# A change to a kernel

A Trainium2 kernel in raw Bass. Each change is traced through the code before it is run; then its result is given, and at the end why.

## The inputs

From the reference program:

~~~python
D_MODEL = 1024
BATCH = 1
SEQ = 256
DEPTH = 2
GRID_W = 64
CTX_LEN = 256
HEAD_DIM = 64
ROPE_THETA = 10000.0
EPS = 1e-6
NEG_INF = -1e30
Q_BLOCK = 128
POOL_GROUPS = 4
POOL_GROUP_DIM = 64
POOL_DIM = POOL_GROUPS * POOL_GROUP_DIM
POOL_WINDOWS = (2, 4, 8, 16)
B_Q_HEADS = 12
B_KV_HEADS = 4
D_IN_EVEN = POOL_DIM + (B_Q_HEADS + 2 * B_KV_HEADS) * HEAD_DIM
D_MIX_EVEN = POOL_DIM + B_Q_HEADS * HEAD_DIM
C_Q_HEADS = 16
C_KV_HEADS = 4
WINDOW = 128
D_IN_ODD = (C_Q_HEADS + 2 * C_KV_HEADS) * HEAD_DIM
D_MIX_ODD = C_Q_HEADS * HEAD_DIM
PEER_HEADS = 8
PEER_NKEYS = 128
PEER_N_EXPERTS = PEER_NKEYS * PEER_NKEYS
PEER_DKEY = 256
PEER_TOPK = 16
PEER_CHUNK = 128
N_EVEN = (DEPTH + 1) // 2
N_ODD = DEPTH // 2
kernel_name = "hybrid_pool_gqa_swa_peer_dit"
_drawn_inputs = setup_inputs
def setup_inputs(seed: int = 0) -> dict:
    key = jax.random.key(seed)
    ks = jax.random.split(key, 24)
    D = D_MODEL
    nrm = jax.random.normal
    f32 = jnp.float32
    return {
        "x": nrm(ks[0], (BATCH, SEQ, D), f32),
        "c": nrm(ks[1], (BATCH, D), f32),
        "ctx": nrm(ks[2], (BATCH, CTX_LEN, D), f32),
        "c_ctx": nrm(ks[3], (D,), f32),
        "ada_w": nrm(ks[4], (DEPTH, D, 6 * D), f32) * (0.5 * D ** -0.5),
        "ada_b": nrm(ks[5], (DEPTH, 6 * D), f32) * 0.02,
        "norm1_g": 1.0 + 0.05 * nrm(ks[6], (DEPTH, D), f32),
        "norm2_g": 1.0 + 0.05 * nrm(ks[7], (DEPTH, D), f32),
        "final_g": 1.0 + 0.05 * nrm(ks[8], (D,), f32),
        "e_w_in": nrm(ks[9], (N_EVEN, D, D_IN_EVEN), f32) * D ** -0.5,
        "e_q_norm_g": 1.0 + 0.05 * nrm(ks[10], (N_EVEN, HEAD_DIM), f32),
        "e_k_norm_g": 1.0 + 0.05 * nrm(ks[11], (N_EVEN, HEAD_DIM), f32),
        "e_pool_w": nrm(ks[12], (N_EVEN, POOL_GROUPS, POOL_GROUP_DIM, POOL_GROUP_DIM), f32) * POOL_GROUP_DIM ** -0.5,
        "e_pool_scale": 1.0 + 0.1 * nrm(ks[13], (N_EVEN, POOL_DIM), f32),
        "e_w_out": nrm(ks[14], (N_EVEN, D_MIX_EVEN, D), f32) * D_MIX_EVEN ** -0.5,
        "o_w_in": nrm(ks[15], (N_ODD, D, D_IN_ODD), f32) * D ** -0.5,
        "o_sink": nrm(ks[16], (N_ODD, C_Q_HEADS), f32) * 0.5,
        "o_w_out": nrm(ks[17], (N_ODD, D_MIX_ODD, D), f32) * D_MIX_ODD ** -0.5,
        "p_w_q": nrm(ks[18], (DEPTH, D, PEER_HEADS * PEER_DKEY), f32) * D ** -0.5,
        "p_keys1": nrm(ks[19], (DEPTH, PEER_NKEYS, PEER_DKEY // 2), f32) * (PEER_DKEY // 2) ** -0.5,
        "p_keys2": nrm(ks[20], (DEPTH, PEER_NKEYS, PEER_DKEY // 2), f32) * (PEER_DKEY // 2) ** -0.5,
        "p_u": nrm(ks[21], (DEPTH, PEER_N_EXPERTS, D), f32) * D ** -0.5,
        "p_v": nrm(ks[22], (DEPTH, PEER_N_EXPERTS, D), f32),
    }
def setup_inputs(seed=0):
    import zlib
    import numpy as np
    out = dict(_drawn_inputs(seed))
    spreads = {}
    factors = {'e_q_norm_g': 3.848, 'e_k_norm_g': 4.708, 'o_sink': 32.169}
    for name, (base, spread) in spreads.items():
        noise = np.random.default_rng([zlib.crc32(name.encode()), seed]).standard_normal(out[name].shape)
        drawn = base * np.exp(spread * noise) if base else spread * noise
        out[name] = jnp.asarray(drawn.astype(out[name].dtype))
    for name, factor in factors.items():
        out[name] = (out[name] * factor).astype(out[name].dtype)
    return out
~~~

## The kernel

This version passes the check below. Parts that the changes do not touch are left out, as marked.

~~~python
from contextlib import ExitStack
import concourse.bass as bass
from concourse import mybir
F32 = mybir.dt.float32
U32 = mybir.dt.uint32
I32 = mybir.dt.int32
ALU = mybir.AluOpType
ACT = mybir.ActivationFunctionType
AX = mybir.AxisListType
P = 128
D = 1024
KC = D // P
DEPTH = 2
LAT, CTX, PART = 0, 1, 2
HD = 64
NKV = 4
QH = (12, 16)
QOFF = (256, 0)
# ... lines 19 to 28 stand in the diff
NKEYS = 128
NEXP = NKEYS * NKEYS
NU = NV = 8
STEPS1 = 129
# ... lines 33 to 38 left out
SH1, SC1, G1, SH2, SC2, G2 = range(6)
HALVES = 12
PAIR01 = 9
ORDER = ((2, 3, 0, 1), (0, 1))
def units(l):
    return [(tt, h) for tt in range(2) for h in range(0, QH[l], 2)]
def att_close(l, st, lo, n, between):
    s = [("attA", l, st, lo), ("attA", l, st, lo + 1), ("attM", l, st, lo), ("attM", l, st, lo + 1), ("attR", l, st, lo)]
    for i in range(lo, n):
        s += [("attA", l, st, i + 2)] if i + 2 < n else []
        s += [("attB", l, st, i)]
        s += [("attC", l, st, i - 1)] if i > lo else []
        s += [("attM", l, st, i + 2)] if i + 2 < n else []
        s += [("attR", l, st, i + 1)] if i + 1 < n else []
        s += [("attV", l, st, i - 1)] if i > lo else []
        s += between.get(i, [])
    return s + [("attC", l, st, n - 1), ("attV", l, st, n - 1)]
def att_wide(f, l, st, start, lo, hi):
    for i in range(lo, hi):
        n = start + i - lo
        f.setdefault(n + 3, []).append(("attV", l, st, i))
        f.setdefault(n + 2, []).extend([("attR", l, st, i), ("attB", l, st, i), ("attC", l, st, i)])
        f.setdefault(n + 1, []).append(("attM", l, st, i))
        f.setdefault(n, []).append(("attA", l, st, i))
def choices(l, tile):
    pairs = [(h, h + 1) for h in range(0, PH, 2)]
    return [(0,), (1,)] + pairs[1:] if tile == ORDER[l][0] else pairs
def choice(l, tile, h):
    return ("topk", l, tile, next(heads for heads in choices(l, tile) if h in heads))
def choose(f, l, tile, heads, steps):
    for n, item in zip(steps, [("topk", l, tile, heads, p) for p in range(3)] + [("ixT", l, tile, heads), ("ixD", l, tile, heads)]):
        f.setdefault(n, []).append(item)
def put(f, n, *items):
    f.setdefault(n, []).extend(items)
def out_blocks(f, l, tiles, start):
    for c in range(D // CW):
        put(f, start + 2 * c, ("out", l, tiles, c))
        put(f, start + 2 * c + 1, ("outD", l, tiles, c))
# ... lines 77 to 87 left out
                s += fills.get(n, [])
                n += 1
    return s + [("experts_end", l)]
# ... lines 91 to 102 stand in the diff
    choose(f, l, t, (2, 3), steps)
def front0():
    ctx = (2, 3)
    s = [("prep",), ("ada", 0, 0, 2), ("adaT", 0, 0, 2), ("adaD", 0, 0, 2)]
    s += [("normA", 0, 1, 2), ("normA", 0, 1, 3), ("normB", 0, 1, 2), ("normB", 0, 1, 3)]
    s += [("ada", 0, 2, 2), ("adaT", 0, 2, 2), ("adaD", 0, 2, 2)]
    s += [("hT", 0, 1, ctx), ("in", 0, 2, ctx), ("ada", 0, 4, 2)]
    s += [("rope", 0, t, "k", p) for t in ctx for p in range(2)]
# ... lines 111 to 171 stand in the diff
    choose(f, 0, 1, (4, 5), (93, 94, 96, 97, 98))
    choose(f, 0, 1, (6, 7), (104, 105, 106, 107, 108))
    put(f, 73, ("normA", 1, 1, 2), ("normA", 1, 1, 3))
# ... lines 175 to 181 left out
    for n, c in zip((103, 105, 107), (2, 0, 1)):
        put(f, n, ("in", 1, c, (0,)))
    put(f, 110, ("rope", 1, 0, "qk", 1))
# ... lines 185 to 198 stand in the diff
def fills1():
    first, second = (0,), (1,)
    f = {}
# ... lines 202 to 215 left out
    for heads, n in zip(((6, 7), (0, 1), (2, 3), (4, 5)), (24, 25, 27, 29)):
# ... lines 217 to 224 left out
SCHEDULE = front0() + gather_stages(0, fills0()) + front1() + gather_stages(1, fills1()) + [("normA", 1, 3, 1), ("normB", 1, 3, 1)]
AT = {s: i for i, s in enumerate(SCHEDULE)}
# ... lines 227 to 232 left out
KV1 = ("in", 1, 2, (1,))
# ... lines 234 to 243 left out
        elif k in ("ada", "in", "poolA", "poolB"):
# ... lines 245 to 280 left out
def work_banks():
    banks, before, user, freed = {}, {}, {}, {b: (-1, b) for b in range(4)}
    for n, (name, eng, place, release, count) in enumerate(WORK):
        free = sorted((x for x in range(4) if freed[x][0] <= place), key=lambda x: (name[0] == "ixT" and x < 2, freed[x]))
        b = (0, 1) if count == PAIR01 else tuple(free[:count])
        assert all(x in free for x in b) and len(b) == min(count, 2), name
        banks[name] = b
        before[name] = sorted({user[x] for x in b if x in user}, key=str)
        user.update({x: name for x in b})
        freed.update({x: (release, n) for x in b})
    return banks, before
# ... lines 292 to 297 stand in the diff
def block_order():
# ... lines 299 to 334 stand in the diff
         *[(("wr", s, a), "uv"[a], STEPS1 + 33, STEPS1 + 65) for s in range(WSLOTS) for a in range(2)]]
def gather_rows():
    rows, order, fills, used, last = {}, {}, {}, {}, {}
# ... lines 338 to 345 left out
        last[w] = (kind, n)
# ... lines 347 to 361 left out
class Count:
    def __init__(self, sem, names):
        self.sem, self.pos = sem, {n: i + 1 for i, n in enumerate(names)}
    def at(self, *name):
        return self.pos[name]
def program(nc, t):
# ... lines 368 to 370 left out
    with es:
        def sb(name, shape, dt=F32):
            return es.enter_context(nc.sbuf_tensor(name, shape, dt))
        def sem(name):
            return es.enter_context(nc.semaphore(name))
        X = sb("X", [P, 4, D])
        H = sb("H", [P, 4, D])
        HTS = [sb(n, [P, KC, 2 * P]) for n in ("HTL", "HTC")]
        BC = sb("BC", [P, 5, D])
        SCR = sb("SCR", [P, 4096])
        WR = sb("WR", [P, WSLOTS, KC // 2, CW])
        RING = sb("RING", [P, NU + NV, D])
# ... lines 383 to 391 left out
        YT = [[r_.rearrange("p (c n) -> p c n", c=8) for r_ in rows]
              for rows in ((H[:, 0, :], SCR[:, 1024:2048], RING[:, 0, :], H[:, 0, :]), (H[:, 0, :], SCR[:, 3072:4096]))]
        SC = SCR[:, :].rearrange("p (t s n) -> p t s n", t=2, s=16)
        PR = {(0, CTX): SCR[:, 2048:3072], (0, LAT): SCR[:, 0:1024], (1, LAT): SCR[:, 2048:4096]}
        PT = {(0, CTX): SCR[:, 3072:4096], (0, LAT): H[:, 3, :], (1, LAT): H[:, 2:4, :].rearrange("p a b -> p (a b)")}
        PR, PT = [{k: v.rearrange("p (r h n) -> p r h n", h=2, n=256 if k[1] == CTX else 512) for k, v in b.items()} for b in (PR, PT)]
        PM = SCR[:, 0:2048].rearrange("p (i g n) -> p i g n", i=2, g=4)
        PL = [r_.rearrange("p (g n) -> p g n", g=2) for r_ in (H[:, 2, 512:1024], RING[:, 9, 0:512])]
        PR[1, PART], PT[1, PART] = PR[1, LAT], PT[1, LAT]
        YP = SCR[:, 0:1024]
        M1, L1, MN, AL, SN, RN = (SCR[:, 1024 + 16 * k:1040 + 16 * k] for k in range(6))
        P2 = SCR[:, 2048:4096].rearrange("p (h n) -> p h n", h=16)
        PT2 = H[:, 2:4, :].rearrange("p a b -> p (a b)").rearrange("p (h n) -> p h n", h=16)
        CG = H[:, 2, 0:512].rearrange("p (t q c n) -> p t q c n", t=2, q=2, c=2)
# ... lines 406 to 456 left out
        WT = sb("WT", [P, 2, TOPK])
        acc = es.enter_context(nc.psum_tensor("acc", [P, 2, D], F32))
# ... lines 459 to 465 stand in the diff
        consts = sem("consts")
        exp_c, silu_done = sem("exp_c"), sem("silu_done")
        norms = [s[1:] for s in named("normA")]
        sumsq = Count(sem("sumsq"), norms)
        sqrted = Count(sem("sqrted"), norms)
        normed = Count(sem("normed"), [s[1:] for s in named("normB")])
# ... lines 472 to 476 left out
        maxed = Count(sem("maxed"), [s[1:] for s in named("attM", "restM")])
        expd = Count(sem("expd"), [s[1:] for s in named("attM", "restE")])
# ... lines 479 to 486 left out
        dotted, gelud, weighted, vsum, updated = (sem(n) for n in ("dotted", "gelud", "weighted", "vsum", "updated"))
# ... lines 488 to 493 left out
        def evac(name):
            if name in act_count:
                return act_evac, act_count[name]
            if name in dve_count:
                return dve_evac, dve_count[name]
            return expd.sem, expd.at(*name[1:])
        def made(name):
            return product, work[name] + 1
# ... lines 502 to 510 left out
        blk = {n: i for i, n in enumerate(BLOCKS)}
# ... lines 512 to 521 left out
        def emptied(row, step):
            return taken_out(*LAST_IN[next(w for w, e in enumerate(EXTRA) if e[0] == row and e[2] <= step < e[3])])
        def slot_rows(slot):
            if slot < WSLOTS:
                return WR[:, slot, :, :]
# ... lines 527 to 535 stand in the diff
            if name == KV1 + (1,):
                return made(KV1 + ("V",))
            halves = [s + (b,) for s in named("ada", "in", "out") for b in range(2 * s[3] - 1 if s[0] == "ada" else 1)]
# ... lines 539 to 547 left out
            return "attC", l, st, max(i for i, (tt, _) in enumerate(units(l)) if 2 * st + tt in tiles)
# ... lines 549 to 551 left out
            return next(s for s in named("hT") if s[1:3] == (l, which) and tile in s[3])
# ... lines 553 to 559 left out
        def _(sp):
            srcs = {"ada": t["ada_w"], "out": (t["e_w_out"], t["o_w_out"]), "in": (t["e_w_in"], t["o_w_in"]),
                    "score": t["p_w_q"]}
            for i, name in enumerate(BLOCKS):
                slot, _, before = SLOTS[i]
                if i == 2:
                    sp.dma_start(X[:, 2:4, :], ctx_d[0].rearrange("(a p) d -> p a d", p=P)).then_inc(loaded["ctx"], 16)
                if name == ("ada", 0, 4, 2, 0):
                    sp.dma_start(RC[:, :, :, :], t["rope"]).then_inc(loaded["small"], 16)
                    sp.dma_start(GN[:, 0, :], t["e_q_norm_g"].partition_broadcast(P)[:, 0, :]).then_inc(loaded["small"], 16)
                    sp.dma_start(GN[:, 1, :], t["e_k_norm_g"].partition_broadcast(P)[:, 0, :]).then_inc(loaded["small"], 16)
                    sp.dma_start(SK[:, :], t["o_sink"].partition_broadcast(P)[:, 0, :]).then_inc(loaded["small"], 16)
# ... lines 572 to 574 left out
                    with nc.allow_non_contiguous_dma(reason="256 words"):
                        sp.dma_start(PS[:, :], t["e_pool_scale"][0].rearrange("(j p) -> p j", p=P)).then_inc(loaded["small"], 16)
                if name == ("ada", 0, 6, 2, 0):
                    sp.dma_start(PM[:, :, :, :], t["pool_m"]).then_inc(loaded["pm"], 16)
                if name == ("out", 0, (2,), 1, 0):
                    sp.dma_start(X[:, 0:2, :], x_d[0].rearrange("(a p) d -> p a d", p=P)).then_inc(loaded["x"], 16)
# ... lines 581 to 591 stand in the diff
                    sp.wait_ge(vsum, 32 * TOPK)
# ... lines 593 to 598 stand in the diff
                    c, jh = name[2] + jh // 2, jh % 2
                w = srcs[kind][l][0] if kind in ("in", "out") else srcs[kind][l]
                sp.dma_start(slot_rows(slot), w.rearrange("(j p) n -> p j n", p=P)[:, 4 * jh:4 * jh + 4, c * CW:(c + 1) * CW]).then_inc(blk_in[slot], 16)
            sp.wait_ge(*evac(("out", 1, (1,), D // CW - 1)))
            sp.dma_start(G1B, t["final_g"].partition_broadcast(P)).then_inc(final_gain, 16)
            for tile in range(2):
                sp.wait_ge(normed.sem, normed.at(1, 3, tile))
                sp.dma_start(out_d[0, tile * P:tile * P + P, :], H[:, 2 + tile, :]).then_inc(stored, 16)
            sp.wait_ge(stored, 32)
        @block.gpsimd
        def _(pool):
# ... lines 610 to 619 left out
            tables = {"u": t["p_u"].rearrange("l n d -> (l n) d"), "v": t["p_v"].rearrange("l n d -> (l n) d")}
            given = set()
            def opened(w):
                (what, *which), first = EXTRA[w][0], EXTRA[w][2]
                if what == "bc":
                    if first == 0:
# ... lines 626 to 632 stand in the diff
                if what == "h":
                    return evac(("hT", 0, 1, (0, 1), 3))
                if what == "htc":
                    return made(("xin", 0, 3)) if first == 35 else made(("in", 1, 2, (2, 3)))
# ... lines 637 to 643 stand in the diff
                    given.add((n // 512, row))
                    users = [b for b, x in zip(BLOCKS, SLOTS) if x[0] == row_slot(n // 512, row[1])]
                    if users:
                        pool.wait_ge(*block_used(users[-1]))
                if before != -1:
                    pool.wait_ge(*(taken_out(*before) if isinstance(before, tuple) else opened(before)))
# ... lines 650 to 657 left out
            def turned(l, c):
                tile, h = ORDER[l][(c - 32 * l) // PH], c % PH
                pool.wait_ge(*evac(("ixT",) + choice(l, tile, h)[1:]))
# ... lines 661 to 680 left out
        def _(dve):
            last = [None, 0]
# ... lines 683 to 690 left out
            def after():
                dve.wait_ge(*last[0])
            def taken(ins, name):
                op(ins, *evac(name))
            def ready(name):
                dve.wait_ge(*made(name))
# ... lines 697 to 708 left out
            def dots(c, q):
# ... lines 710 to 716 left out
            def update(l, tile):
# ... lines 718 to 720 left out
                if n == 0:
                    dve.wait_ge(*evac(("bc", 0, CTX, G2, 1)))
                elif (l, tile) in ((0, 0), (1, 0)):
                    dve.wait_ge(*evac(("bc", l, LAT, G2, 1)))
                for hf in range(2):
                    cols = slice(512 * hf, 512 * hf + 512)
                    if hf == 1:
                        dve.wait_ge(vsum, (n + 1) * PH * TOPK)
# ... lines 729 to 743 left out
            for s in SCHEDULE:
# ... lines 745 to 798 left out
                elif kind == "normA":
                    _, l, which, tile = s
                    if (l, which) == (0, 1):
                        dve.wait_ge(loaded["x" if tile < 2 else "ctx"], 16)
# ... lines 803 to 821 left out
                elif kind == "rope":
                    _, l, tile, which, part = s
                    st, tt = tile // 2, tile % 2
                    nh = {"qk": 16 if l == 0 else 20, "q": 12 if l == 0 else 16, "k": 4}[which]
                    first = {"qk": QOFF[l], "q": QOFF[l], "k": KOFF}[which]
# ... lines 827 to 839 left out
                    if part == 1 and l == 0:
                        dve.wait_ge(hsqrt.sem, hsqrt.at("rope", l, tile, which, 0))
# ... lines 842 to 961 left out
                elif kind == "outD":
                    _, l, tiles, b = s
                    name = ("out",) + s[1:]
                    dve.wait_ge(*evac(("bc", l, tiles[0] // 2, G1, 1)))
# ... lines 966 to 975 left out
                elif kind == "topk":
                    _, l, tile, heads, part = s
# ... lines 978 to 984 left out
                    if part == 0:
                        dve.wait_ge(*evac(score_of(l, tile, heads[-1])))
# ... lines 987 to 991 left out
                    elif part == 1:
                        for dst, src in ((CA, TV), (CI, TF)):
                            o = 0
                            for r0, nr, ncol in CAND:
                                out = dst[:, hs, o:o + nr * ncol].rearrange("p h (a b) -> p h a b", a=nr)
                                first = src[:, 0, hs, r0:r0 + nr].unsqueeze(3).to_broadcast([P, nh, nr, ncol])
                                second = src[:, 1, hs, 0:ncol].unsqueeze(2).to_broadcast([P, nh, nr, ncol])
# ... lines 999 to 1028 left out
                elif kind == "ixD":
                    _, l, tile, heads = s
                    name = ("ixT", l, tile, heads)
# ... lines 1032 to 1038 left out
                        ready(("xin", l, tile))
# ... lines 1040 to 1052 left out
        def _(act):
            def taken(ins, name):
                ins.then_inc(act_evac, 1)
            def ready(name):
                act.wait_ge(*made(name))
# ... lines 1058 to 1068 left out
            for s in SCHEDULE:
# ... lines 1070 to 1085 left out
                elif kind == "hT":
                    _, l, which, tiles = s
                    st, n = tiles[0] // 2, len(tiles) * P
                    if s == ("hT", 1, 1, (2, 3)):
                        for a in range(2):
                            act.wait_ge(*emptied(("htc", a), 35))
# ... lines 1092 to 1103 left out
                elif kind == "in":
                    _, l, c, tiles = s
                    st = tiles[0] // 2
                    if (l, st) == (0, LAT):
                        act.wait_ge(*evac(("out", 0, (3,), D // CW - 1)))
# ... lines 1109 to 1122 stand in the diff
                        parts = [(QKVL[:, tt, c * CW:(c + 1) * CW], 0, 512)] if st == LAT else \
                            [(UN[:, tt, :], 0, 256), (QNC[:, tt, 0:256], 256, 512)] if c == 0 else \
                            [(QNC[:, tt, 256:768], 0, 512)] if c == 1 else [(KN[l][:, tt, :], 0, 256), (VC[:, tt, :], 256, 512)]
# ... lines 1126 to 1128 left out
                elif kind == "poolA":
# ... lines 1130 to 1132 left out
                    taken(nc.scalar.activation(PL[st][o:o + 64, g // 2, :], bank(s)[o:o + 64, 0:256], ACT.Copy), s)
                elif kind == "poolB":
# ... lines 1135 to 1141 stand in the diff
                                                   scale=PS[o:o + 64, g // 2:g // 2 + 1])
                    taken(ins, s)
                elif kind == "rope" and s[4] == 0:
# ... lines 1145 to 1147 left out
                elif kind == "tqk":
                    _, l, tile, which = s
                    cols = slice(tile % 2 * P, tile % 2 * P + P)
# ... lines 1151 to 1157 stand in the diff
                        dst = HTS[tile // 2][:, 4 * j:4 * j + n, cols] if which == "q" else KTS[l][tile // 2][:, :, (tile % 2) * P:(tile % 2) * P + P]
                        taken(nc.scalar.activation(dst, bank(s + (j,))[:, 0:n * P].rearrange("p (c n) -> p c n", c=n), ACT.Copy), s + (j,))
# ... lines 1160 to 1169 left out
                        ins = nc.scalar.activation(probs(PR, l, st, i)[:, hh, 0:384 if st == PART else None], att_scores(name)[:, hh, :], ACT.Exp,
                                                   bias=m[:, 1, hh:hh + 1], scale=SCALE, accum_out=m[:, 2, hh:hh + 1])
                    ins.then_inc(expd.sem, 1)
# ... lines 1173 to 1179 stand in the diff
                            ready(s + (hh,))
                            taken(nc.scalar.activation(probs(PT, l, st, i)[:, hh, 0:n], bank(s + (hh,))[:, 0:n], ACT.Copy), s + (hh,))
                    else:
# ... lines 1183 to 1189 left out
                elif kind == "restT":
                    _, a = s
                    if a == 0:
                        act.wait_ge(*emptied(("h", 0), 89))
# ... lines 1194 to 1205 left out
                elif kind == "bc":
# ... lines 1207 to 1210 left out
                    if (l, st, v) == (0, LAT, G1):
                        act.wait_ge(*evac(("out", 0, (3,), D // CW - 1)))
                    if (l, v) == (1, G1):
                        act.wait_ge(*evac(("out", 0, (0, 1), D // CW - 1)))
# ... lines 1215 to 1217 left out
                elif kind == "score":
                    _, l, tiles, heads = s
# ... lines 1220 to 1247 left out
        def _(pe):
            n_work = [0]
            def begin(name):
# ... lines 1251 to 1253 left out
                for b in BEFORE[name]:
                    pe.wait_ge(*evac(b))
# ... lines 1256 to 1258 left out
            def weights(name):
                slot, count, _ = SLOTS[blk[KEPT.get(name[:-1], name[:-1]) + name[-1:]]]
                pe.wait_ge(blk_in[slot], 16 * count)
# ... lines 1262 to 1264 left out
            def vsums(c, q):
                n, h = c // PH, c % PH
                if q == 0:
                    pe.wait_ge(*evac(("wT", c)))
# ... lines 1269 to 1273 left out
                for hf in range(2):
                    for g in range(4):
# ... lines 1276 to 1279 left out
                        if hf == 1:
                            ins.then_inc(vsum, 1)
                        elif (h, q) == (PH - 1, 3):
                            ins.then_inc(half_sum, 1)
            for s in SCHEDULE:
# ... lines 1285 to 1309 left out
                elif kind == "adaT":
                    _, l, k, n = s
                    pe.wait_ge(*evac(("ada", l, k, n)))
                    o = begin(s)
                    for i in range(4):
                        ins = nc.tensor.matmul(o[:, 2 * n * i:2 * n * (i + 1)], MROW[:, named("ada").index(("ada", l, k, n)) % 2, i * P:i * P + P],
                                               SEL[:, 0:2 * n], start=True, stop=True)
# ... lines 1317 to 1329 left out
                elif kind == "in":
                    _, l, c, tiles = s
                    tokens = turned_in(l, 1, tiles[-1])
                    if s == KV1:
                        o = begin(s + ("K",))
                        for jh in range(2):
                            pe.wait_ge(*evac(tokens + (jh,)))
# ... lines 1337 to 1343 left out
                    for jh in range(2):
                        pe.wait_ge(*evac(tokens + (len(tokens[3]) * (jh + 1) - 1,)))
# ... lines 1346 to 1363 left out
                elif kind == "tqk":
# ... lines 1365 to 1368 left out
                    else:
                        pe.wait_ge(roped.sem, roped.at(l, tile, "qk" if (l, tile, "qk") in roped.pos else which))
# ... lines 1371 to 1382 left out
                elif kind == "attA":
# ... lines 1384 to 1387 left out
                    pe.wait_ge(*evac(("tqk", l, tile, "q", 1)))
                    for k_tile in {CTX: (2, 3), LAT: (0, 1, 2, 3), PART: (0, 2, 3)}[st]:
                        pe.wait_ge(*evac(("tqk", l, k_tile, "k", 0)))
                    begin(s)
                    if not wide(l, st, i) and i >= 2:
                        pe.wait_ge(*evac(s[:3] + (i - 2,)))
# ... lines 1394 to 1417 left out
                elif kind == "attC":
# ... lines 1419 to 1422 left out
                    pe.wait_ge(*evac(("attB", l, st, i, 1 if wide(l, st, i) else 0)))
# ... lines 1424 to 1445 left out
                elif kind == "restA":
                    _, a = s
                    begin(s)
                    pe.wait_ge(*evac(("tqk", 1, 1, "k", 0)))
# ... lines 1450 to 1462 left out
                elif kind == "restC":
                    _, a = s
                    pe.wait_ge(*evac(("restB", a, 1)))
# ... lines 1466 to 1472 left out
                elif kind == "restT":
                    _, a = s
                    pe.wait_ge(*evac(("restC", a)))
# ... lines 1476 to 1479 left out
                elif kind == "poolA":
                    _, st, g = s
                    q0 = 64 * (g % 2)
                    pe.wait_ge(loaded["pm"], 16 if st == CTX else 32)
# ... lines 1484 to 1489 left out
                elif kind == "poolB":
# ... lines 1491 to 1493 left out
                    pe.wait_ge(*evac(("poolA", st, g)))
# ... lines 1495 to 1506 left out
                elif kind == "out":
                    _, l, tiles, b = s
                    st = tiles[0] // 2
                    pe.wait_ge(*evac(attended(l, st, tiles)))
                    if l == 0:
                        pe.wait_ge(*evac(("poolB", st, 3)))
# ... lines 1513 to 1522 left out
                elif kind == "score":
                    _, l, tiles, heads = s
# ... lines 1525 to 1527 left out
                    for h in heads if len(tiles) == 1 else ():
                        o = begin(s + ("Q", h))
                        for j in range(KC):
                            if h == heads[0] and j % 4 == 0:
                                pe.wait_ge(*evac(tokens + (j // 4,)))
# ... lines 1533 to 1535 left out
                    for h in heads if len(tiles) == 1 else ():
                        pe.wait_ge(*evac(s + ("Q", h)))
# ... lines 1538 to 1541 left out
                    for h in heads if len(tiles) == 1 else ():
                        pe.wait_ge(*evac(s + ("T", h)))
# ... lines 1544 to 1550 left out
                    for h in heads:
                        o = begin(s + ("Q", h))
                        for half in range(2):
                            cols = slice((2 * (h % 2) + half) * P, (2 * (h % 2) + half + 1) * P)
                            for j in range(KC):
                                if (h, half, j % 4) == (heads[0], 0, 0):
                                    pe.wait_ge(*evac(tokens + (len(tokens[3]) * (j // 4 + 1) - 1,)))
# ... lines 1558 to 1569 left out
                elif kind == "ixT":
                    _, l, tile, heads = s
                    pe.wait_ge(chosen.sem, chosen.at("topk", l, tile, heads))
# ... lines 1573 to 1602 left out
def shape_constants(seq, head_dim):
# ... lines 1604 to 1607 left out
    rope = np.zeros((2, 128, 2, head_dim), np.float32)
# ... lines 1609 to 1624 left out
def kernel(**inputs):
# ... lines 1626 to 1630 left out
    rope, pool_m = shape_constants(256, 64)
# ... lines 1632 to 1639 left out
~~~

## The check

Each version is built for the chip and then run in the instruction-level simulator with its race detector on. The run must end, and the outputs must be finite and agree with the reference within bounds. A version can fail by a data race, a semaphore race, a deadlock, NaN or inf, wrong values, a read of memory that it has not written, or a refusal by the build. The simulator fills memory that was never written with NaN and refuses most reads of bytes that still belong to an earlier tile. The race detector takes semaphore waits and drains, with what follows from them, as order. Queue order serves between TensorE's matmuls and transposes, except in the row-tile case below; on another engine it does not order a compute instruction's write after an earlier compute instruction's read, whatever the distance. It also counts as data races, when nothing orders them, two engines on one PSUM bank and 32-partition quadrant, reads included; two matmuls from different row tiles of one tiling mode into one bank and quadrant; and two Pool instructions in which different Q7 cores both read or both write the same 16 partitions, the cores being counted from each operand's start partition. A wait on an engine's compute instruction covers its earlier compute instructions. Most reads of SBUF or PSUM bytes last written under another tensor's name are refused, padding included.

## Change 1, to the kernel above

~~~diff
--- before.py
+++ after.py
@@ -19,10 +19,14 @@
 KOFF, VOFF, DIN = 1024, 1280, 1536
 CW = 512
 WSLOTS = 3
-EARLY_ROWS = (3, 5, 7, 10, 12, 14)
-EARLY_DOTS, EARLY_SUMS = ((3, 4, 5), (6, 7, 8))
+EARLY_ROWS = (3, 5, 8, 10, 12, 14)
+EARLY_DOTS, EARLY_SUMS = ((3, 4), (5, 6, 7, 8))
 XSLOT = WSLOTS + len(EARLY_ROWS)
 RSLOTS = tuple(range(XSLOT + 1, XSLOT + 9))
+LSLOT, USLOT, SSLOT = (RSLOTS[-1] + n for n in (1, 2, 3))
+HOMES = {("in", 0, 1, (2,)): (LSLOT, USLOT), ("ada", 1, 2, 1): (0, 1), ("ada", 1, 3, 1): (2, 3), ("ada", 0, 8, 2): (5, 6, 7, 8),
+         ("ada", 0, 10, 2): (4, LSLOT, USLOT, 3), ("ada", 1, 0, 2): (4, USLOT, 3, SSLOT),
+         ("out", 0, (2,), 0): (5, 6), ("out", 0, (2,), 1): (7, 8), ("score", 0, (2,), (0,)): (0, 1), ("score", 0, (2,), (2, 3)): (2, LSLOT)}
 EPS = 1e-6
 PH = 8
 TOPK = 16
@@ -91,12 +95,15 @@
 def first_choice(l, tiles, then=()):
     t = ORDER[l][0]
     heads = choices(l, t)[0]
-    s = [("score", l, tiles, heads), ("xin", l, t), *[("topk", l, t, heads, p) for p in range(3)]]
-    s += [("score", l, tiles, (1,)), ("topk", l, t, (1,), 0), ("topk", l, t, (1,), 1)]
+    first = [("topk", l, t, heads, p) for p in range(3)]
+    s = [("score", l, tiles, heads), ("xin", l, t), *first[0:2]]
+    s += [("score", l, tiles, (1,)), first[2]]
+    s += [("topk", l, t, (1,), 0), ("topk", l, t, (1,), 1)]
     return s + [("score", l, tiles, (2, 3)), *then]
 def next_choices(f, l, t, steps):
-    put(f, 0, ("ixT", l, t, (0,)))
-    put(f, 1, ("ixD", l, t, (0,)))
+    heads = choices(l, t)
+    put(f, 0, ("ixT", l, t, heads[0]))
+    put(f, 1, ("ixD", l, t, heads[0]))
     put(f, 0, ("topk", l, t, (1,), 2))
     put(f, 1, ("ixT", l, t, (1,)))
     put(f, 2, ("ixD", l, t, (1,)))
@@ -111,61 +118,60 @@
     s += [("in", 0, 0, ctx), ("adaT", 0, 4, 2), ("adaD", 0, 4, 2), ("ada", 0, 6, 2)]
     s += [("poolA", CTX, 0), ("poolA", CTX, 1), ("tqk", 0, 2, "k"), ("tqk", 0, 3, "k"), ("poolA", CTX, 2), ("poolA", CTX, 3)]
     s += [("in", 0, 1, (2,)), ("rope", 0, 2, "q", 0), ("rope", 0, 2, "q", 1), ("in", 0, 1, (3,)), ("adaT", 0, 6, 2), ("adaD", 0, 6, 2)]
-    s += [("poolB", CTX, g) for g in range(4)]
-    s += [("tqk", 0, 2, "q")]
-    s += att_close(0, CTX, 0, 12, {0: [("rope", 0, 3, "q", 0)], 1: [("rope", 0, 3, "q", 1), ("ada", 0, 8, 2)], 2: [("tqk", 0, 3, "q")],
-                                   3: [("adaT", 0, 8, 2)], 4: [("adaD", 0, 8, 2)], 5: [("bc", 0, CTX, G1)]})
-    s += [("out", 0, (2,), 0), ("outD", 0, (2,), 0), ("out", 0, (2,), 1), ("ada", 1, 0, 2), ("outD", 0, (2,), 1), ("normA", 0, 2, 2), ("normB", 0, 2, 2),
+    s += [("poolB", CTX, g) for g in range(4)] + [("tqk", 0, 2, "q"), ("ada", 1, 2, 1)]
+    s += att_close(0, CTX, 0, 12, {0: [("rope", 0, 3, "q", 0), ("ada", 1, 3, 1), ("adaT", 1, 2, 1)], 1: [("rope", 0, 3, "q", 1), ("adaD", 1, 2, 1)],
+                                   2: [("tqk", 0, 3, "q"), ("adaT", 1, 3, 1), ("ada", 0, 8, 2)], 3: [("adaD", 1, 3, 1), ("adaT", 0, 8, 2)],
+                                   4: [("adaD", 0, 8, 2)], 5: [("bc", 0, CTX, G1), ("ada", 0, 10, 2)], 7: [("adaT", 0, 10, 2)], 8: [("adaD", 0, 10, 2)]})
+    s += [("out", 0, (2,), 0), ("outD", 0, (2,), 0), ("out", 0, (2,), 1), ("outD", 0, (2,), 1), ("normA", 0, 2, 2), ("ada", 1, 0, 2), ("normB", 0, 2, 2),
           ("adaT", 1, 0, 2), ("hT", 0, 2, (2,)), ("adaD", 1, 0, 2)]
-    s += [("score", 0, (2,), (0,)), ("xin", 0, 2), *[("topk", 0, 2, (0,), p) for p in range(3)]]
-    s += [("score", 0, (2,), (1,)), ("ada", 0, 10, 2), ("topk", 0, 2, (1,), 0), ("topk", 0, 2, (1,), 1)]
-    return s + [("adaT", 0, 10, 2), ("adaD", 0, 10, 2)]
+    return s + first_choice(0, (2,))
 def fills0():
     ctx, lat = (2, 3), (0, 1)
     f = {}
-    put(f, 0, ("out", 0, (3,), 0), ("outD", 0, (3,), 0), ("out", 0, (3,), 1))
-    next_choices(f, 0, 2, (3, 4, 5, 6, 7))
-    put(f, 1, ("outD", 0, (3,), 1), ("normA", 0, 2, 3))
-    put(f, 2, ("normB", 0, 2, 3), ("hT", 0, 2, (3,)), ("score", 0, ctx, (2, 3)))
-    put(f, 3, ("score", 0, (3,), (0, 1)))
-    put(f, 4, ("score", 0, ctx, (4, 5)))
-    put(f, 4, ("ada", 1, 2, 1), ("adaT", 1, 2, 1), ("adaD", 1, 2, 1))
-    put(f, 5, ("score", 0, ctx, (6, 7)))
-    put(f, 5, ("ada", 1, 3, 1))
-    put(f, 6, ("adaT", 1, 3, 1), ("adaD", 1, 3, 1))
-    put(f, 6, ("bc", 0, CTX, G2))
-    choose(f, 0, 2, (4, 5), (8, 9, 10, 11, 12))
-    choose(f, 0, 2, (6, 7), (13, 14, 15, 16, 17))
-    choose(f, 0, 3, (0, 1), (18, 19, 20, 21, 22))
-    choose(f, 0, 3, (2, 3), (23, 24, 25, 26, 27))
-    choose(f, 0, 3, (4, 5), (28, 30, 32, 33, 34))
+    next_choices(f, 0, 2, (3, 4, 6, 7, 8))
+    put(f, 0, ("out", 0, (3,), 0))
+    put(f, 1, ("out", 0, (3,), 1))
+    put(f, 2, ("outD", 0, (3,), 0), ("outD", 0, (3,), 1))
+    put(f, 3, ("normA", 0, 2, 3))
+    put(f, 4, ("normB", 0, 2, 3), ("hT", 0, 2, (3,)))
+    put(f, 5, ("score", 0, (3,), (0, 1)))
+    put(f, 6, ("score", 0, (3,), (2, 3)))
+    put(f, 8, ("score", 0, ctx, (4, 5)))
+    put(f, 12, ("score", 0, ctx, (6, 7)))
+    put(f, 9, ("bc", 0, CTX, G2))
+    choose(f, 0, 2, (4, 5), (9, 10, 11, 12, 13))
+    choose(f, 0, 2, (6, 7), (14, 15, 16, 17, 18))
+    choose(f, 0, 3, (0, 1), (19, 20, 21, 22, 23))
+    choose(f, 0, 3, (2, 3), (24, 25, 26, 27, 28))
+    choose(f, 0, 3, (4, 5), (29, 31, 32, 33, 34))
     choose(f, 0, 3, (6, 7), (36, 38, 39, 40, 41))
-    put(f, 4, ("normA", 0, 1, 0), ("normA", 0, 1, 1))
-    put(f, 5, ("normB", 0, 1, 0), ("normB", 0, 1, 1))
-    put(f, 6, ("hT", 0, 1, lat))
-    put(f, 6, ("tables",))
-    for n, c in zip((7, 9, 12), (2, 0, 1)):
+    late = 3
+    put(f, 5, ("normA", 0, 1, 0), ("normA", 0, 1, 1))
+    put(f, 6, ("normB", 0, 1, 0), ("normB", 0, 1, 1))
+    put(f, 7, ("hT", 0, 1, lat))
+    put(f, 8, ("tables",))
+    for n, c in zip((10, 14, 16), (2, 0, 1)):
         put(f, n, ("in", 0, c, lat))
     for tile, n in zip(lat, (14, 19)):
         for part in range(3):
-            put(f, n + part, ("rope", 0, tile, "qk", part))
+            put(f, late + n + part, ("rope", 0, tile, "qk", part))
     for g in range(4):
-        put(f, 20 + g, ("poolA", LAT, g))
-        put(f, 24 + g, ("poolB", LAT, g))
-    put(f, 23, ("tqk", 0, 0, "q"), ("tqk", 0, 0, "k"))
-    put(f, 25, ("tqk", 0, 1, "q"), ("tqk", 0, 1, "k"))
-    put(f, 27, ("bc", 0, LAT, G1))
-    att_wide(f, 0, LAT, 28, 0, 12)
-    out_blocks(f, 0, lat, 43)
-    put(f, 48, ("normA", 0, 2, 0), ("normA", 0, 2, 1))
-    put(f, 49, ("normB", 0, 2, 0), ("normB", 0, 2, 1))
-    put(f, 50, ("hT", 0, 2, lat))
-    for h, n in zip(range(0, PH, 2), (51, 54, 58, 62)):
+        put(f, late + 20 + g, ("poolA", LAT, g))
+        put(f, late + 24 + g, ("poolB", LAT, g))
+    put(f, late + 23, ("tqk", 0, 0, "q"), ("tqk", 0, 0, "k"))
+    put(f, late + 25, ("tqk", 0, 1, "q"), ("tqk", 0, 1, "k"))
+    put(f, late + 27, ("bc", 0, LAT, G1))
+    att_wide(f, 0, LAT, late + 28, 0, 12)
+    out_blocks(f, 0, lat, late + 43)
+    put(f, late + 48, ("normA", 0, 2, 0), ("normA", 0, 2, 1))
+    put(f, late + 49, ("normB", 0, 2, 0), ("normB", 0, 2, 1))
+    put(f, late + 50, ("hT", 0, 2, lat))
+    for h, n in zip(range(0, PH, 2), (54, 57, 61, 65)):
         put(f, n, ("score", 0, lat, (h, h + 1)))
     put(f, 60, ("bc", 0, LAT, G2))
-    choose(f, 0, 0, (0, 1), (53, 54, 55, 56, 57))
-    choose(f, 0, 0, (2, 3), (58, 59, 60, 61, 62))
-    choose(f, 0, 0, (4, 5), (66, 68, 70, 71, 72))
+    choose(f, 0, 0, (0, 1), (56, 57, 58, 59, 60))
+    choose(f, 0, 0, (2, 3), (61, 62, 63, 64, 65))
+    choose(f, 0, 0, (4, 5), (67, 68, 70, 71, 72))
     choose(f, 0, 0, (6, 7), (74, 76, 78, 79, 80))
     choose(f, 0, 1, (0, 1), (81, 82, 83, 84, 85))
     choose(f, 0, 1, (2, 3), (87, 88, 89, 90, 91))
@@ -185,14 +191,15 @@
     put(f, 111, ("rope", 1, 0, "qk", 2))
     put(f, 113, ("tqk", 1, 0, "q"), ("tqk", 1, 0, "k"))
     att_wide(f, 1, PART, 114, 0, 8)
-    put(f, 127, ("mask", 1), ("ada", 1, 4, 2))
+    put(f, 127, ("mask", 1))
     return f
 def front1():
     first, second = (0,), (1,)
-    s = [("normA", 1, 1, 1), ("adaT", 1, 4, 2), ("mask", 0), ("normB", 1, 1, 1), ("hT", 1, 1, second),
-         ("adaD", 1, 4, 2), ("in", 1, 2, second), ("rope", 1, 1, "k", 1), ("rope", 1, 1, "k", 2), ("bc", 1, LAT, G1), ("tqk", 1, 1, "k")]
-    s += [("restA", 0), ("restM", 0), ("restE", 0), ("restA", 1), ("restM", 1), ("inV",), ("restB", 0), ("restE", 1), ("restS", 0), ("restB", 1)]
-    s += [("restS", 1), ("restC", 0), ("restY", 0), ("restC", 1), ("restT", 0), ("ada", 1, 6, 2), ("restY", 1), ("restT", 1)]
+    s = [("normA", 1, 1, 1), ("mask", 0), ("normB", 1, 1, 1), ("hT", 1, 1, second),
+         ("in", 1, 2, second), ("rope", 1, 1, "k", 1), ("rope", 1, 1, "k", 2), ("tqk", 1, 1, "k")]
+    s += [("restA", 0), ("restM", 0), ("restE", 0), ("restA", 1), ("restM", 1), ("inV",), ("restB", 0), ("restE", 1), ("ada", 1, 4, 2),
+          ("restS", 0), ("restB", 1), ("restS", 1), ("restC", 0), ("restY", 0), ("restC", 1), ("adaT", 1, 4, 2), ("restT", 0), ("adaD", 1, 4, 2),
+          ("ada", 1, 6, 2), ("restY", 1), ("restT", 1), ("bc", 1, LAT, G1)]
     s += [("out", 1, first, 0), ("adaT", 1, 6, 2), ("outD", 1, first, 0), ("out", 1, first, 1), ("adaD", 1, 6, 2), ("outD", 1, first, 1),
           ("normA", 1, 2, 0), ("ada", 1, 8, 2), ("normB", 1, 2, 0), ("hT", 1, 2, first), ("adaT", 1, 8, 2), ("adaD", 1, 8, 2)]
     return s + first_choice(1, first, [("ada", 1, 10, 2), ("adaT", 1, 10, 2)])
@@ -292,6 +299,7 @@
 BANKS, BEFORE = work_banks()
 KEPT = {("in", 0, 1, (3,)): ("in", 0, 1, (2,)), ("out", 0, (3,), 0): ("out", 0, (2,), 0), ("out", 0, (3,), 1): ("out", 0, (2,), 1),
         ("score", 0, (2,), (1,)): ("score", 0, (2,), (0,)), ("score", 0, (3,), (0, 1)): ("score", 0, (2,), (0,)),
+        ("score", 0, (3,), (2, 3)): ("score", 0, (2,), (2, 3)),
         ("score", 1, (0,), (1,)): ("score", 1, (0,), (0,)), ("score", 1, (1,), (6, 7)): ("score", 1, (0,), (6, 7)),
         ("in", 1, 2, (0,)): ("in", 1, 2, (2, 3))}
 LAST_USE = {first: last for last, first in KEPT.items()}
@@ -299,36 +307,40 @@
     o = []
     for s in SCHEDULE:
         if s[0] in ("ada", "in", "out", "score") and s not in KEPT:
-            o += [s + (jh,) for jh in range(2 * s[3] if s[0] == "ada" else 2)]
+            n = o.index(("ada", 1, 0, 2, 0)) if s[:3] == ("score", 0, (2,)) else len(o)
+            o[n:n] = [s + (jh,) for jh in range(2 * s[3] if s[0] == "ada" else 2)]
     return o
 BLOCKS = block_order()
 def block_slots():
-    end = AT["ada", 1, 4, 2]
+    end = AT[KV1]
     sums = [AT["experts", l, ORDER[l][0], 1, 0] for l in range(DEPTH)]
     dots = [AT["experts", l, ORDER[l][0], 0, 0] for l in range(DEPTH)]
-    slots, users, idle = [], {}, {s: (-1, s) for s in range(XSLOT + 1)}
+    turned = AT["hT", 0, 1, (0, 1)]
+    slots, users, idle = [], {}, {s: (-1, s) for s in (*range(XSLOT + 1), LSLOT, USLOT, SSLOT)}
     idle.update({s: (AT["experts_end", 0], s) for s in RSLOTS})
     for i, name in enumerate(BLOCKS):
         at, last = AT[name[:-1]], AT[LAST_USE.get(name[:-1], name[:-1])]
-        free = [*range(WSLOTS if last < sums[0] or at >= end else 2)] + [XSLOT] * (at >= end)
-        free += EARLY_DOTS if last < dots[0] else ()
+        free = [*range(WSLOTS if last < turned or at >= end else 2)] + [XSLOT] * (at >= end)
+        free += [*EARLY_DOTS] + [USLOT] * (at > AT["in", 0, 1, (3,)]) if last < dots[0] else []
         free += EARLY_SUMS if last < sums[0] else ()
+        free += [LSLOT] if last < turned else []
         free += RSLOTS[:4] if AT["experts_end", 0] < at and last < dots[1] and name[:3] != ("ada", 1, 10) else ()
         free += RSLOTS[4:] if AT["experts_end", 0] < at and last < sums[1] else ()
-        slot = min(free, key=lambda s: idle[s] if s != 2 or at < end else max(idle[s], (AT["ada", 1, 4, 2], -1)))
+        slot = HOMES[name[:-1]][name[-1]] if name[:-1] in HOMES else min(free, key=lambda s: idle[s] if s != 2 or at < end else max(idle[s], (end, -1)))
+        assert idle[slot][0] < at, name
         idle[slot] = (last, i)
         u = users.setdefault(slot, [])
         slots.append((slot, len(u) + 1, u[-1] if u else None))
         u.append(name)
     return slots
 def row_slot(l, r):
-    return next((s for s in ((WSLOTS + EARLY_ROWS.index(x) for x in EARLY_ROWS if x <= r < x + 2) if l == 0 else
-                             (RSLOTS[r // 2],))), None)
+    early = {1: USLOT, **{x: WSLOTS + n for n, x in enumerate(EARLY_ROWS)}}
+    return next((early[x] for x in (r, r - 1) if x in early), None) if l == 0 else RSLOTS[r // 2]
 SLOTS = block_slots()
-EXTRA = [(("bc", 1), "u", 0, 5), (("bc", 2), "u", 0, 5), (("h", 0), "v", 4, 22),
-         (("wr", 2, 0), "v", 6, 123), (("wr", 2, 1), "v", 6, 123), (("h", 3), "v", 8, 27),
+EXTRA = [(("bc", 1), "u", 0, 5), (("bc", 2), "u", 0, 5), (("h", 0), "v", 5, 25),
+         (("wr", 2, 0), "v", 8, 123), (("wr", 2, 1), "v", 8, 123), (("h", 3), "v", 9, 30),
          (("htc", 0), "v", 35, 75), (("htc", 1), "v", 35, 75),
-         (("h", 1), "u", 45, 111), (("h", 0), "u", 50, 78), (("bc", 0), "u", 49, 101), (("bc", 1), "u", 49, 101), (("bc", 2), "u", 49, 101),
+         (("h", 1), "u", 48, 111), (("h", 0), "u", 53, 78), (("bc", 0), "u", 53, 101), (("bc", 1), "u", 53, 101), (("bc", 2), "u", 53, 101),
          (("x", 2), "v", 78, STEPS1 + 65), (("x", 3), "v", 78, STEPS1 + 65), (("htc", 0), "u", 84, 127), (("htc", 1), "u", 84, 127),
          (("h", 0), "u", 89, 128), (("h", 0), "u", STEPS1, STEPS1 + 65),
          (("bc", 1), "v", STEPS1 + 20, STEPS1 + 65), (("bc", 2), "v", STEPS1 + 20, STEPS1 + 65), (("bc", 4), "v", STEPS1 + 20, STEPS1 + 65), (("h", 1), "u", STEPS1 + 20, STEPS1 + 65),
@@ -459,7 +471,7 @@
         wk = es.enter_context(nc.psum_tensor("wk", [P, 4, 512], F32))
         loaded = {n: sem("ld_" + n) for n in ("rows", "keys", "x", "ctx", "small", "pm")}
         final_gain = sem("final_gain")
-        blk_in = [sem(f"blk{i}") for i in range(RSLOTS[-1] + 1)]
+        blk_in = [sem(f"blk{i}") for i in range(SSLOT + 1)]
         first_half = sem("first_half")
         product = sem("product")
         act_evac, dve_evac = sem("act_evac"), sem("dve_evac")
@@ -527,9 +539,11 @@
             if slot in RSLOTS:
                 r = 2 * RSLOTS.index(slot)
                 return RING[:, r:r + 2, :].rearrange("p a b -> p (a b)").rearrange("p (k n) -> p k n", k=KC // 2)
-            if slot == XSLOT:
-                return HTS[CTX][:, :, :].rearrange("p k n -> p (k n)").rearrange("p (k n) -> p k n", k=KC // 2)
-            r = EARLY_ROWS[slot - WSLOTS]
+            if slot in (XSLOT, LSLOT):
+                return HTS[CTX if slot == XSLOT else LAT][:, :, :].rearrange("p k n -> p (k n)").rearrange("p (k n) -> p k n", k=KC // 2)
+            if slot == SSLOT:
+                return SCR[:, 2048:4096].rearrange("p (k n) -> p k n", k=KC // 2)
+            r = 1 if slot == USLOT else EARLY_ROWS[slot - WSLOTS]
             return RING[:, r:r + 2, :].rearrange("p a b -> p (a b)").rearrange("p (k n) -> p k n", k=KC // 2)
         def block_used(name):
             name = LAST_USE.get(name[:-1], name[:-1]) + name[-1:]
@@ -581,11 +595,13 @@
                 if name == ("out", 0, (0, 1), 0, 0):
                     sp.wait_ge(scores_used.sem, scores_used.at(*choice(0, 2, 7)))
                     sp.dma_start(PM[:, :, :, :], t["pool_m"]).then_inc(loaded["pm"], 16)
+                if name == KV1 + (0,):
+                    sp.wait_ge(vsum, 32 * TOPK - 8)
                 if before:
                     sp.wait_ge(*block_used(before))
-                    if slot == 2 and AT[before[:-1]] < AT["ada", 1, 4, 2] <= AT[name[:-1]]:
+                    if slot == 2 and AT[before[:-1]] < AT[KV1] <= AT[name[:-1]]:
                         for a in range(2):
-                            sp.wait_ge(*emptied(("wr", 2, a), 6))
+                            sp.wait_ge(*emptied(("wr", 2, a), 8))
                 elif slot in RSLOTS[:4]:
                     sp.wait_ge(dotted, 32 * TOPK)
                 elif slot in RSLOTS:
@@ -593,6 +609,11 @@
                 elif slot == XSLOT:
                     for a in range(2):
                         sp.wait_ge(*emptied(("htc", a), 84))
+                elif slot == USLOT:
+                    sp.wait_ge(*evac(("tqk", 0, 3, "k", 0)))
+                    sp.wait_ge(*evac(("poolA", CTX, 3)))
+                elif slot == SSLOT:
+                    sp.wait_ge(*made(("attC", 0, CTX, 11)))
                 kind, l, jh = name[0], name[1], name[-1]
                 c = name[3] if kind == "out" else name[3][0] // 2 if kind == "score" else name[2]
                 if kind == "ada":
@@ -626,7 +647,7 @@
                         return evac(("tqk", 0, 3, "q", 1))
                     return evac(("out", 0, (0, 1), 1)) if first < STEPS1 else made(("attC", 1, LAT, 15))
                 if what == "h" and which[0] == 0:
-                    return (made(("out", 0, (3,), 1)) if first == 4 else made(("out", 0, (0, 1), 1)) if first == 50 else
+                    return (made(("out", 0, (3,), 1)) if first == 5 else made(("out", 0, (0, 1), 1)) if first == 53 else
                             evac(("tqk", 1, 3, "k", 0)) if first == 89 else made(("out", 1, (0,), 1)))
                 if what == "h" and which[0] == 1:
                     return made(("attA", 0, LAT, 11)) if first < STEPS1 else made(("attA", 1, LAT, 15))
@@ -637,7 +658,7 @@
                 if what == "x":
                     return normed.sem, normed.at(1, 1, 3)
                 return block_used([b for b, s in zip(BLOCKS, SLOTS) if s[0] == which[0] and
-                                   (first > STEPS1 or AT[b[:-1]] < AT["experts", 0, ORDER[0][0], 1, 0])][-1])
+                                   (first > STEPS1 or AT[b[:-1]] < AT["hT", 0, 1, (0, 1)])][-1])
             def gather(kind, n, rows):
                 row, _, before = ROWS[kind, n]
                 if row[0] == "ring" and (n // 512, row) not in given:
@@ -1109,14 +1130,14 @@
                     elif (l, st) == (1, LAT):
                         act.wait_ge(*evac(("out", 0, (0, 1), D // CW - 1)))
                     if s == ("in", 1, 2, (2, 3)):
-                        act.wait_ge(*emptied(("h", 0), 50))
+                        act.wait_ge(*emptied(("h", 0), 53))
                     if s == KV1:
                         ready(s + ("K",))
                         taken(nc.scalar.activation(QKVL[:, 1, KOFF:KOFF + 256], bank(s + ("K",))[:, 0:256], ACT.Copy), s + ("K",))
                         continue
                     elif (c, tiles[0]) == (2, 0):
                         for a in range(1 - l, 3):
-                            act.wait_ge(*emptied(("bc", a), 49 * l))
+                            act.wait_ge(*emptied(("bc", a), 53 * l))
                     ready(s)
                     for a, tile in enumerate(tiles):
                         tt = tile % 2
@@ -1135,7 +1156,7 @@
                     _, st, g = s
                     o = 64 * (g % 2)
                     if (st, g) == (LAT, 0):
-                        act.wait_ge(*emptied(("h", 0), 4))
+                        act.wait_ge(*emptied(("h", 0), 5))
                     ready(s)
                     for tt in range(2):
                         ins = nc.scalar.activation(YT[0][2 * st + tt][o:o + 64, g // 2, :], bank(s)[o:o + 64, tt * P:tt * P + P], ACT.Copy,
@@ -1151,7 +1172,7 @@
                     if (l, tile // 2) == (1, CTX):
                         act.wait_ge(updated, 8)
                     elif s == ("tqk", 1, 0, "k"):
-                        act.wait_ge(*emptied(("h", 1), 45))
+                        act.wait_ge(*emptied(("h", 1), 48))
                     for j in range(2 if which == "q" else 1):
                         ready(s + (j,))
                         n = min(4, QH[l] // 2 - 4 * j) if which == "q" else NKV
@@ -1173,7 +1194,7 @@
                 elif kind == "attB":
                     _, l, st, i = s
                     if (l, st, i) == (0, LAT, 0):
-                        act.wait_ge(*emptied(("h", 3), 8))
+                        act.wait_ge(*emptied(("h", 3), 9))
                     if wide(l, st, i):
                         n = 384 if st == PART else 512
                         for hh in range(2):
~~~

### Trace

**Step 1. Hunks in order.**
- Constants: `EARLY_ROWS` goes from (3,5,7,10,12,14) to (3,5,8,10,12,14). The dots slots become 3,4 and the sums slots 5..8. `LSLOT`, `USLOT`, `SSLOT` and a fixed table `HOMES` are new.
- `first_choice`/`next_choices`: the topk parts of the first head are interleaved with the next score.
- `front0`/`fills0`: ada 1,2 and ada 1,3 move forward into the context attention, ada 0,10 moves too, and latent work shifts by `late = 3`.
- `fills1` side and `front1`: ada 1,4 moves behind inV, and bc moves.
- `KEPT`: one more score pair is reused.
- `block_order`/`block_slots`/`row_slot`/`EXTRA`: new insertion place, new slots, new step numbers.
- `blk_in`: 21 semaphores. `slot_rows`: slots in HTS[LAT], SCR 2048:4096 and RING 1:3.
- SP stream: new waits for USLOT, SSLOT and KV1.
- Pool and ACT: the constants passed to `emptied` and `opened` follow `EXTRA`.

**Step 2. Slot numbers.** `WSLOTS` = 3 and six early rows give `XSLOT` = 9, RSLOTS = 10..17, `LSLOT` = 18, `USLOT` = 19, `SSLOT` = 20. `range(SSLOT + 1)` gives 21 semaphores, so index 20 exists. The rows under the ring slots are: 3 → 3,4; 4 → 5,6; 5 → 8,9; 6 → 10,11; 7 → 12,13; 8 → 14,15; USLOT → 1,2. A slot holds 4 × 512 words = 8192 bytes, which is two rows of 4096. The geometry fits.

**Step 3. What else lives in those rows?** Two printed aliases use RING in the front: `YT[0][2]` at `RING[:, 0, :]`, and `PL = [... for r_ in (H[:, 2, 512:1024], RING[:, 9, 0:512])]`. Row 0 is in no slot. Row 9 formerly lay between slot 5 (rows 7,8) and slot 6 (rows 10,11), outside all of them. Now it is the second half of slot 5. With `CTX` = 1, `PL[CTX]` is row 9, words 0..511. The question is whether a block is loaded into slot 5 while PL is live.

**Step 4. Allocation by hand.** For early blocks `free` is 0,1,2,3,4,5,6,7,8,18, and `USLOT` is excluded up to in 0,1,(3,). The smallest `idle` wins.
- ada 0,0 (4 blocks): 0,1,2,3.
- ada 0,2 (4): 4,5,6,7.
- in 0,2 (2): 8,18.
- ada 0,4 (4): 0,1,2,3.
- in 0,0 (2): 4,5.
- ada 0,6 (4): 6,7,8,18.
- in 0,1,(2,): 18,19 by `HOMES`.
- ada 1,2: 0,1. ada 1,3: 2,3.
- ada 0,8: 5,6,7,8.

Slot 5 therefore holds in 0,0 block 1, then ada 0,8 block 0.

**Step 5. in 0,0 block 1 against poolA.** The pool writes PL by `activation(PL[st][o:o + 64, g // 2, :], bank(s)..., ACT.Copy)`. poolA is scheduled after in 0,0, and ACT waits `ready(s)` on the TensorE product of poolA. TensorE matmuls complete in order, so the slot-5 reads of in 0,0 are over by then. This pair is ordered by that product wait.

**Step 6. ada 0,8 block 0 against the pool.** Its SP code has `before` = in 0,0 block 1, so it executes `sp.wait_ge(*block_used(before))`. That covers TensorE's use of the weights of in 0,0, which comes before poolA in the schedule. The slot is 5, so no other branch applies. Waits of earlier blocks on SP also count:
- in 0,1 block 0, slot 18: last use of ada 0,6 block 3.
- in 0,1 block 1, slot 19: `evac(("tqk", 0, 3, "k", 0))` and `evac(("poolA", CTX, 3))`.
- ada 1,2 in slots 0,1 and ada 1,3 in slots 2,3: the four ada 0,4 blocks used.

None of the printed name tests matches a block between in 0,1 and ada 0,8. The poolA writes are thus ordered before the DMA by the USLOT wait. The readers of PL remain.

**Step 7. The readers.** poolB CTX on TensorE waits with `pe.wait_ge(*evac(("poolA", st, g)))` and consumes the poolA result. Its matmul operand lines are left out, but PL is what that wait protects. In the schedule poolB follows in 0,1,(3,), which needs blocks 18 and 19 landed. SP does not wait for their landing: after issuing in 0,1 block 1 it passes the already satisfied ada 0,4 waits, issues four DMAs, then issues ada 0,8 block 0 into rows 8,9. Nothing on that path waits for a poolB product or evacuation. The DMA write of row 9, words 0..511 (k = 2 of the slot), and the matmul reads of poolB are concurrent.

**Step 8. Could DMA queueing order it?** in 0,1 block 1 and ada 0,8 leave from one queue. The Trainium skill's DMA page says the completion semaphore is the ordering an author has, and that queue position is no substitute. Even if blocks landed in order, poolB starts only after in 0,1 block 1 lands, which gives no upper bound for poolB. The suspicion follows through to a race.

**Step 9. Build-time asserts.** `assert idle[slot][0] < at`: ada 0,10 takes 4,18,19,3, whose last users are in 0,0, in 0,1,(3,) twice and ada 1,3, all earlier. ada 1,0 takes 4,19,3,20 after ada 0,10. out takes 5..8 after ada 0,8; score takes 0,1 after ada 1,2 and 2,18 after ada 1,3 and ada 0,10. All hold.

**Step 10. SP order.** The score blocks are inserted ahead of ada 1,0 block 0. They wait on ada 1,2, ada 1,3 and ada 0,10, all of which TensorE runs before ada 1,0. No cycle appears. SSLOT (SCR 2048:4096) waits for the last context attC, after the reads of PT[(0,CTX)] at 3072:4096; PR at 2048:3072 is read earlier in that chain.

**Step 11. Remaining constants.** `EXTRA` first steps 5, 8, 9, 48, 53 are matched in `emptied(("h", 0), 5)`, `("wr", 2, a), 8`, `("h", 3), 9`, `("h", 1), 48`, `53 * l`, and `first == 5`, `first == 53` in `opened`. These agree. The gather bookkeeping is left out in part.

**Step 12. Weighing.** The asserts looked at pass and no hang shows. The expected first failure is the ada 0,8 block 0 load into RING rows 8,9 against poolB CTX reading `RING[:, 9, 0:512]`, unordered on every schedule. Wrong pool values could follow from it, but the race detector should meet the pair itself. The forecast is a data race.

Verdict before the run: it fails with a data race (chance of passing: 4 in 100).

### Result

The version failed with a data race.

~~~text
RaceCondition: Single-core race (core 0)
READ(RING) without proper synchronization with prior op WRITE(RING) that updates blk5 to 48, but this READ only waited on blk5 >= 32. The prior op is SDMA packets on HWDGE queue of SP (qSPDynamicHW) engines 0,1,2,3,4,5,6,7,8,9,10,11,12,13,14,15 (#35 on engine 0).
Prior Instruction I-105 :  SP DMACopy wait:S[product]>=13 out=[dt.float32@RING_set+8192:[[16384, 128], [512, 4], [1, 512]]] in=[dt.float32@in_ada_w_set+4096:[[6144, 128], [786432, 4], [1, 512]]] queue=qSPDynamicHW mode=Copy oob_is_err=True cce_op=AluOpType.bypass single_packet=False ant_dge_precooked=True  update:S[blk5]+=16
Current Instruction I-12918 :  PE Matmult wait:S[act_evac]>=18 out=[dt.float32@wk_set+1024:[[2048, 64], [1, 256]]] in=[dt.float32@RING_set+9216:[[16384, 64], [1, 256]], dt.float32@PW_set:[[128, 64], [1, 64]]] start_tensor_calc=True stop_tensor_calc=True tile_size=(64, 64) tile_position=(0, 0)  update:S[product]++1
~~~

## Trying a fix

Steps 6 and 7 found this fault. I-105, raising blk5 to 48, is slot 5's third load, ada 0,8 block 0, from column 4096 into rows 8 and 9. It waits only for `product` 13. I-12918 is poolB CTX reading `RING_set+9216`, row 9. A repair can order the load after poolB's last product.

~~~diff
--- before.py
+++ after.py
@@ -596,4 +596,6 @@
                     sp.wait_ge(scores_used.sem, scores_used.at(*choice(0, 2, 7)))
                     sp.dma_start(PM[:, :, :, :], t["pool_m"]).then_inc(loaded["pm"], 16)
+                if name == ("ada", 0, 8, 2, 0):
+                    sp.wait_ge(*made(("poolB", CTX, 3)))
                 if name == KV1 + (0,):
                     sp.wait_ge(vsum, 32 * TOPK - 8)
~~~

The product of poolB CTX group 3 covers the four groups' reads of row 9, so the load is ordered after all of them. No cycle should arise: every block needed up to poolB is issued earlier on SP, and ada 0,8 is first used in the attention. Slots, counts and space stay as they were. The remaining risk is a second fault hidden behind this one, in the new slots over SCR, HTS or RING, whose other users are partly left out. Chance of passing: 72 in 100.

The patched version passed the check.

The pass confirms that SP's wait for poolB CTX group 3 closes the reported pair; the patched version was not run on a chip. It cures the fault and keeps the change's slots. It gives up an overlap: later blocks on SP wait too, though only slot 5 needs it. Moving `PL` to row 7, in no early slot, is another place. "It waits only for `product` 13" holds for the instruction: SP had already waited for poolA.

## Why change 1 failed

A load that overwrites a buffer last read by another engine's compute instruction has to be ordered after that read, by a wait that covers it. The rule comes from the check's race detector. Before the change no early slot held row 9, since slot 5 was rows 7,8 and slot 6 rows 10,11. A chip could be harmed: ada weights may replace `PL` before poolB reads it, giving wrong values (not run).

The trace in hindsight. Right, by the real cause. Steps 3, 6 and 7 decided it.
Step 4, "Slot 5 therefore holds in 0,0 block 1, then ada 0,8 block 0": its own list puts ada 0,2 block 1 there first, so ada 0,8 is third, matching 48.
Step 1, "`fills1` side and `front1`: ada 1,4 moves": the removed `put(f, 127, ...)` entry stands in `fills0`.
Step 3, "Row 0 is in no slot": the first of `RSLOTS` is `RING[:, 0:2, :]`, and row 9 is likewise in one of them; this holds only for the early slots, and the verdict does not rest on it.
Step 7 inferred poolB's operand from the printed wait, since the operand lines are left out; the message's offset 9216 confirms it. Steps 9 to 11 checked asserts, SP order and constants only in part; the patched version, which adds one wait, passes with them as they stand, which settles those doubts for the simulator. No second fault was named.

To carry over. When a change moves a weight slot inside a shared buffer, list every other alias into the new rows, and check that the waits ahead of the load, on its instruction or earlier on its issuing engine, cover the alias's last reader and not only its writer.
